# A change to a kernel

A Trainium2 kernel in raw Bass. Each change is traced through the code before it is run; then its result is given, and at the end why.

## The inputs

From the reference program:

~~~python
D_MODEL = 1024
BATCH = 1
SEQ = 512
DEPTH = 1
DEC_BATCH = 1
DEC_SEQ = 2048
PAST_LEN = 128
MIX_WIDTH = D_MODEL
FOURIER_WIDTH = D_MODEL // 2
N_FOURIER_GROUPS = 4
FOURIER_GROUP = FOURIER_WIDTH // N_FOURIER_GROUPS
HEAD_DIM = 64
N_HEADS = (MIX_WIDTH - FOURIER_WIDTH) // HEAD_DIM
N_KV_HEADS = 2
Q_PER_KV = N_HEADS // N_KV_HEADS
ATTN_WIDTH = N_HEADS * HEAD_DIM
KV_WIDTH = N_KV_HEADS * HEAD_DIM
IN_WIDTH = FOURIER_WIDTH + ATTN_WIDTH + 2 * KV_WIDTH
WINDOW = 128
BLOCK = 128
D_FF = 4 * D_MODEL
LN_EPS = 1e-5
DEEPNORM_ALPHA = (2.0 * DEPTH) ** 0.25
DEEPNORM_BETA = (8.0 * DEPTH) ** -0.25
NEG_BIG = -1e30
kernel_name = 'hymba_fnet_swa_alibi_deepnorm_encoder'
_drawn_inputs = setup_inputs
def setup_inputs(seed: int = 0) -> dict:
    key = jax.random.key(seed)
    ks = jax.random.split(key, 16)
    f32 = jnp.float32
    nrm = lambda k, shape, s: jax.random.normal(k, shape, f32) * s
    return {
        'x_prompt': nrm(ks[0], (BATCH, SEQ, D_MODEL), 1.0),
        'x_sample': nrm(ks[1], (DEC_BATCH, DEC_SEQ, D_MODEL), 1.0),
        'ln_emb_g': 1.0 + nrm(ks[2], (D_MODEL,), 0.02),
        'ln_emb_b': nrm(ks[3], (D_MODEL,), 0.02),
        'w_in': nrm(ks[4], (DEPTH, D_MODEL, IN_WIDTH), D_MODEL ** -0.5),
        'w_fourier': nrm(ks[5], (DEPTH, N_FOURIER_GROUPS, FOURIER_GROUP, FOURIER_GROUP), FOURIER_GROUP ** -0.5),
        'sink_logits': nrm(ks[6], (DEPTH, N_HEADS), 0.5),
        'w_out': nrm(ks[7], (DEPTH, MIX_WIDTH, D_MODEL), DEEPNORM_BETA * MIX_WIDTH ** -0.5),
        'ln_mix_g': 1.0 + nrm(ks[8], (DEPTH, D_MODEL), 0.02),
        'ln_mix_b': nrm(ks[9], (DEPTH, D_MODEL), 0.02),
        'w_ff1': nrm(ks[10], (DEPTH, D_MODEL, D_FF), D_MODEL ** -0.5),
        'w_ff2': nrm(ks[11], (DEPTH, D_FF, D_MODEL), DEEPNORM_BETA * D_FF ** -0.5),
        'ln_ffn_g': 1.0 + nrm(ks[12], (DEPTH, D_MODEL), 0.02),
        'ln_ffn_b': nrm(ks[13], (DEPTH, D_MODEL), 0.02),
    }
def setup_inputs(seed=0):
    import zlib
    import numpy as np
    out = dict(_drawn_inputs(seed))
    spreads = {}
    factors = {'ln_emb_b': 2.796,
     'sink_logits': 8.0,
     'ln_mix_g': 7.653,
     'ln_mix_b': 7.287,
     'ln_ffn_g': 8.284,
     'ln_ffn_b': 7.924}
    for name, (base, spread) in spreads.items():
        noise = np.random.default_rng([zlib.crc32(name.encode()), seed]).standard_normal(out[name].shape)
        drawn = base * np.exp(spread * noise) if base else spread * noise
        out[name] = __import__('jax').numpy.asarray(drawn.astype(out[name].dtype))
    for name, factor in factors.items():
        out[name] = (out[name] * factor).astype(out[name].dtype)
    return out
~~~

## The kernel

This version passes the check below. Parts that the changes do not touch are left out, as marked.

~~~python
import itertools
import math
from contextlib import ExitStack
import numpy as np
import concourse.bass as bass
from concourse import mybir
F32 = mybir.dt.float32
F32R = mybir.dt.float32r
ACT = mybir.ActivationFunctionType
ALU = mybir.AluOpType
P = 128
D = 1024
KT = D // P
SEQS = ((0, 512), (512, 2048))
TOK = sum(s for _, s in SEQS)
GRP = 512
NG = TOK // GRP
TPG = GRP // P
NT = TOK // P
FOUR = 512
NFG = 4
FOURIER_HALF = P // 2
HD = 64
NH = 8
# ... lines 25 to 29 left out
FROW = VROW + NKV * HD
UNITS = IN_W // P
# ... lines 32 to 34 left out
QSCALE = -1.0 / math.sqrt(HD)
# ... lines 36 to 49 left out
def split_mm(tensor, out, w_hi, w_lo, m_hi, m_lo, first, last, again=False):
# ... lines 51 to 56 left out
class Phase:
    def __init__(self, nc, ctx, phase, held):
        self.nc, self.ctx, self.phase, self.held, self.used = nc, ctx, phase, held, []
# ... lines 60 to 64 left out
    def sb(self, name, shape, dt=F32):
        return self.ctx.enter_context(self.nc.sbuf_tensor(f"{self.phase}_{name}", shape, dt))
    def ps(self, name, shape):
        return self.ctx.enter_context(self.nc.psum_tensor(f"{self.phase}_{name}", shape, F32))
    def sem(self, name):
        self.used.append(self.nc.alloc_semaphore(f"{self.phase}_{name}"))
        return self.used[-1]
# ... lines 72 to 78 stand in the diff
        al = Phase(nc, ctx, "a", held)
        x_nrm = place[:, 0:TPG * D].rearrange("p (j c) -> p j c", j=TPG)
        xg_own, gain, shift = (place[:, (TPG + i) * D:(TPG + i + 1) * D] for i in range(3))
        w_raw = place[:, (TPG + 3) * D:]
# ... lines 83 to 89 left out
        stage = al.sb("stage", [P, 4, GRP])
# ... lines 91 to 96 left out
        bank = al.ps("bank", [P, 8, 512])
# ... lines 98 to 105 left out
        x_ld, x_free = al.sems("x_ld", TPG), al.sem("x_free")
        stats_done, var_done, rstd_done = al.sem("stats_done"), al.sem("var_done"), al.sem("rstd_done")
        xn_ready = al.sem("xn_ready")
# ... lines 109 to 121 stand in the diff
            return len(range(s, UNITS, 4))
        block = al.block()
        @block.sync
        def _(sp):
# ... lines 126 to 146 left out
            def store_sums(g, j):
                sp.wait_ge(quad_done, 4 * g + j + 1)
                sp.sem_inc(passed, 1)
                sp.dma_start(t_d[bass.ds((4 * g + j) * P, P), :].rearrange("p (b c) -> p b c", b=4),
                             quad[:, j % 2, :, :]).then_inc(t_st[j % 2], 16)
# ... lines 152 to 155 left out
            def store_up(p):
                sp.wait_ge(quad_done, 4 * (NG - 1) + p + 1)
# ... lines 158 to 164 stand in the diff
                if more:
# ... lines 166 to 208 stand in the diff
                for j in range(TPG):
                    pool.wait_ge(x_free, (g - 1) * TPG + j + 1)
                    pool.dma_start(x_in[:, j, :], x[bass.ds(g * GRP + j * P, P), :]).then_inc(x_ld[j], 16)
# ... lines 212 to 231 left out
        def _(dve):
# ... lines 233 to 334 left out
            for i, (raw, hi, lo) in enumerate(first_tables):
# ... lines 336 to 338 left out
                dve.wait_ge(t_raw_ld[i], 16)
                dve.tensor_copy(hi, raw)
                dve.drain()
# ... lines 342 to 348 stand in the diff
                act.sem_inc(stage_st[s], 16)
            for j in range(TPG):
                act.sem_inc(xn_st[j], 16)
# ... lines 352 to 363 left out
            def body(g, first):
                early = 3 if first else KT
                if first:
                    for k in range(early):
                        w_high_rest(k)
                for k in range(KT):
                    act.wait_ge(turned, g * KT + KT + k + 1)
                    act.copy(xt_hi[:, k, :], bank[:, k, :]).then_inc(xt_hi_done, 1)
                if first:
                    for k in range(KT):
# ... lines 374 to 384 stand in the diff
                body(g, False)
        @block.tensor
        def _(pe):
            pe.sem_inc(turned, KT)
            pe.wait_ge(ident_in, 16)
            def body(g, first):
# ... lines 391 to 398 left out
                else:
                    pe.wait_ge(xn_ready, g * TPG + TPG)
                    for k in range(KT):
                        pe.wait_ge(stage_done, g * UNITS + (k + 9 if k < UNITS - 8 else k + 1))
                        for j in range(TPG):
# ... lines 404 to 419 stand in the diff
                                      xt_lo[:, k, :], k == 0, k == KT - 1)
                    mm.then_inc(proj_done, 1)
# ... lines 422 to 425 left out
    q, half = n // 4, n // 2
# ... lines 427 to 430 left out
    first, middle = (u[:, :, at] if len(u.shape) == 3 else u[:, at:at + 1] for at in (0, size // 2))
# ... lines 432 to 435 left out
def fold_short(dve, u_short, half_fold, ends, bias):
    size = SEQS[0][1]
    halves = half_fold.rearrange("p h (i s) -> p h i s", i=4)
    parts = ((slice(0, 2), ALU.subtract), (slice(2, 4), ALU.add))
    for tiles, op in parts:
        for h, (a, b, _) in enumerate(half_sums(u_short[:, tiles, :], size, op)):
            dve.tensor_tensor(halves[:, h, tiles, :], a, b, op)
    end_terms(dve, ends, bias, 0, u_short[:, 2:4, :], size)
    dve.drain()
    to = u_short.rearrange("p i t -> p (i t)")[:, 0:1024].rearrange("p (k i s) -> p k i s", k=2, i=4)
# ... lines 446 to 454 stand in the diff
    EVEN = COUNT * STEP
# ... lines 456 to 466 left out
    ENDS = {0: 0, 3: 2, 4: 3, 5: 4, 6: 5}
    with ExitStack() as ctx:
        al = Phase(nc, ctx, "b", held)
        chan, wf, in_ld = mixing
# ... lines 471 to 477 stand in the diff
        u_left = al.sb("u_left", [P, LONG + SHORT])
# ... lines 479 to 488 stand in the diff
        U_LD = {"sine0": 32, "sine1": 32, "left_short": 64, "left": 64, "cosine0": 16, "cosine1": 16}
        turned, z_hi_done, z_split = al.sem("turned"), al.sem("z_hi_done"), al.sem("z_split")
        mix_made, mix_done = al.sem("mix_made"), al.sem("mix_done")
# ... lines 492 to 500 stand in the diff
        def y_read(n, part):
            return ([(y_act, 2 * n + part + 1)] if n in BY_ACT else []) + (
# ... lines 503 to 506 left out
        def _(sp):
            tok0, size = SEQS[1]
            tok, tok_short = slice(tok0, tok0 + size), slice(SEQS[0][0], SEQS[0][0] + SHORT)
            def rows(at, count, cols):
                return proj_d[FROW + at:FROW + at + count, cols]
            def load_sines(i, u, loaded):
                for half in range(2):
                    sp.dma_start(u[half * HD:(half + 1) * HD, :], rows(FOUR // 2 + i * P + (1 - half) * HD, HD, tok)
                                 ).then_inc(loaded, 16)
            def load_left(cols, at, loaded):
                for g in range(NFG):
# ... lines 518 to 532 stand in the diff
            sp.wait_ge(short_act, NFG)
            sp.wait_ge(short_dve, NFG)
            sp.dma_start(heads_d[0:FOUR, tok_short].rearrange("(g c) t -> c g t", c=P),
                         out[0].rearrange("p (g t) -> p g t", t=SHORT)).then_inc(out_st[0], 16)
            for g in range(NFG):
# ... lines 538 to 549 stand in the diff
        @block.vector
        def _(dve):
            def fold(n):
                dve.wait_ge(u_ld[n], U_LD[units[n]])
                size = SHORT if is_short(n) else LONG
                q, u = size // 4, place[n][:, 0:size]
                cosine = not units[n].startswith("sine")
                dve.drain()
                for h, (a, b, op) in enumerate(half_sums(u, size, ALU.add if cosine else ALU.subtract)):
                    dve.tensor_tensor(half_fold[:, h, 0:q], a, b, op)
                if cosine:
                    end_terms(dve, ends, bias, ENDS[n], u, size)
                dve.drain()
                for kind in range(2):
                    dve.tensor_tensor(folds(n)[:, kind, :], half_fold[:, 0, 0:q], half_fold[:, 1, 0:q],
                                      ALU.add if cosine == (kind == 0) else ALU.subtract).then_inc(fold_done, 1)
            def table_low(i):
                hi, lo = tables[2 + i]
                dve.wait_ge(t_hi_done, i + 1)
                dve.tensor_tensor(lo, raw_tables[i], hi.bitcast(F32), ALU.subtract).then_inc(t_split, 1)
# ... lines 570 to 607 left out
            def mirrored_long(g):
# ... lines 609 to 615 stand in the diff
                                ).then_inc(long_dve, 1)
# ... lines 617 to 625 stand in the diff
            for n in range(2, N - 1):
                fold(n + 1)
# ... lines 628 to 635 left out
        def _(act):
# ... lines 637 to 639 left out
            def z_high(n):
                w = folds(n).shape[2]
                if n >= 2:
                    act.wait_ge(summed, 2 * (n - 1))
                for kind in range(2):
# ... lines 645 to 650 stand in the diff
# ... lines 651 to 693 left out
            def straight_long(g):
# ... lines 695 to 701 stand in the diff
                act.wait_ge(mixed_long, 2 * i + 2)
# ... lines 703 to 710 stand in the diff
            z_high(3)
# ... lines 712 to 722 left out
        def _(pe):
            def turn(n):
                if n:
# ... lines 726 to 733 stand in the diff
            def sums(n, part):
                if n > 1 or n and part:
                    for sem, count in y_read(n - 1, part):
# ... lines 737 to 801 left out
            for n in range(N):
# ... lines 803 to 808 left out
# ... lines 809 to 815 stand in the diff
    PT_BACK = (2, 2, 5, 3, 3, 3, 3, 3)
    with ExitStack() as ctx:
        al = Phase(nc, ctx, "c", held)
        k_raw, vt_raw, q_raw, snk, k_ld, v_ld, q_ld, snk_in = operands
        bias = al.sb("bias", [P, NH, 3 * P])
        ka = al.sb("ka", [P, NKV, TOK], F32R)
        kb = al.sb("kb", [P, NKV, TOK], F32R)
# ... lines 823 to 828 stand in the diff
        den = al.sb("den", [P, 2, NH])
        rden = al.sb("rden", [P, 2, NH])
# ... lines 831 to 837 stand in the diff
        pv = al.ps("pv", [P, 2, NH, HD])
# ... lines 839 to 844 left out
# ... lines 845 to 851 stand in the diff
        lasts = [(t + s) // P - 1 for t, s in SEQS]
# ... lines 853 to 880 left out
            def body(b, s, kbs, nxt):
                for h in range(NH):
                    before(b, s, h, nxt)
                    step(b, s, h, kbs, nxt)
# ... lines 885 to 889 left out
        passed, passed_pool, passed_dve = al.sem("passed"), al.sem("passed_pool"), al.sem("passed_dve")
        heads_v = heads_d[FOUR:, :].rearrange("(k p) t -> p k t", p=P)
        @block.sync
        def _(sp):
            sp.dma_start(bias[:], bias_d).then_inc(bias_in, 16)
            load_w_out(sp)
            def store(b, s, kbs, nxt):
                sp.wait_ge(ot_done, b + 1)
# ... lines 898 to 905 stand in the diff
                wait(pool, q_split, b - 1)
                load_queries(pool, b, s)
# ... lines 908 to 915 left out
            def body(b, s, kbs, nxt):
                if not isinstance(b, int) or b + 2 < NB:
                    load_q(b + 2, s)
# ... lines 919 to 924 stand in the diff
        def _(dve):
# ... lines 926 to 944 left out
            def denominators(b, s):
                dve.wait_ge(sink_exp, b + 1)
                dve.tensor_tensor(den[:, s, :], esum[:, s, :], esink[:, s, :], ALU.add)
                dve.drain()
                dve.reciprocal(rden[:, s, :], den[:, s, :])
# ... lines 950 to 955 stand in the diff
                                  ).then_inc(o_nrm_done, 1)
            def sink_minus_max(b, s):
                dve.drain()
# ... lines 959 to 1084 left out
    chan = np.zeros((P, NFG, 2, P))
    for g in range(NFG):
        c = np.array(fourier_channels(g))
        ends = c == 0
# ... lines 1089 to 1110 left out
def mix_rows(n):
# ... lines 1112 to 1119 stand in the diff
        yg = place2[:, 2 * D + 4 * P:4 * D + 4 * P].rearrange("p (s c) -> p s c", s=2)
        w_hi = al.sb("w_hi", [P, KT, D], F32R)
        w_lo = al.sb("w_lo", [P, KT, D], F32R)
        h_raw, xn, h_ld, xn_ld = first_tiles
        h_hi = al.sb("h_hi", [P, 2, KT, P], F32R)
# ... lines 1125 to 1131 stand in the diff
        mv = al.sb("mv", [P, 2, 2])
# ... lines 1133 to 1139 left out
        mix_done, y_done = al.sem("mix_done"), al.sem("y_done")
# ... lines 1141 to 1147 stand in the diff
        @block.sync
        def _(sp):
            sp.dma_start(gain, ln_g.partition_broadcast(P)).then_inc(const_in, 16)
            sp.dma_start(shift, ln_b.partition_broadcast(P)).then_inc(const_in, 16)
            for n in range(NT):
# ... lines 1153 to 1158 left out
                if n == 13:
                    load_w_first(sp)
            sp.wait_ge(mixed_done, NT // 2)
# ... lines 1162 to 1168 stand in the diff
                pool.wait_ge(h_split, n - 1)
                pool.dma_start(h_raw[:, n % 2, :, :], heads_v[:, :, mix_rows(n)]).then_inc(h_ld[n % 2], 16)
# ... lines 1171 to 1179 left out
                                   ).then_inc(rstd_done, 1)
# ... lines 1181 to 1186 stand in the diff
# ... lines 1187 to 1225 left out
        def _(dve):
# ... lines 1227 to 1230 left out
                                  ALU.subtract).then_inc(h_split, 1)
# ... lines 1232 to 1237 stand in the diff
                    add = dve.scalar_tensor_tensor(y[:, s, cols], xn[:, s, cols], ALPHA, mix[:, s, h, :],
# ... lines 1239 to 1282 left out
        def _(pe):
# ... lines 1284 to 1310 left out
            for n in range(2, NT):
                product(n)
# ... lines 1313 to 1319 stand in the diff
    BANK = {"P1": 0, "P2": 0, "P6": 1, "P7": 1, "P5": 2, "P3": 2, "P4": 3}
    with ExitStack() as ctx:
        al = Phase(nc, ctx, "u", held)
        x_hi = al.sb("x_hi", [P, NPROD, 4, 4, P], F32R)
        x_first, w_raw, x_first_ld, w_ld, (p1, u3, c22, h, h_sum) = first
        NFIRST = len(x_first_ld)
# ... lines 1326 to 1334 left out
        bank = al.ps("bank", [P, 2, 4, 512])
        x_ld = [*x_first_ld, *al.sems("x_ld", NPROD - NFIRST)]
# ... lines 1337 to 1347 left out
        passed = al.sem("passed")
        block = al.block()
        LAST = len(UP_GROUPS) - 1
# ... lines 1351 to 1381 left out
            def store_sums(g, n, p):
                size, col = UP_GROUPS[g][1], first_pair(g) * P
                sp.wait_ge(h_summed, n + 2)
                sp.sem_inc(passed, 1)
                sp.dma_start(h_d[3:7, bass.ds(p * P, P), col:col + size].rearrange("s p c -> p s c"),
                             h_sum[:, :, 0:size]).then_inc(h_sum_st, 16)
            def body(g, p, s, start, end):
                n = g * NP + p
                sp.wait_ge(wb_split, n + 1)
                sp.sem_inc(passed, 1)
                if (g or start) and not end:
                    load_w_sums(p + 1)
                elif end and g < LAST:
                    if g == 0:
                        sp.wait_ge(w_sum_st, 16 * (NP - 2))
                    load_w_sums(0)
                if not end:
                    if not (g == LAST and isinstance(p, int) and p == NP - 2):
                        load_w(n + 2, s, 0 if isinstance(p, int) and p == NP - 2 else p + 2)
                    else:
                        sp.wait_ge(h_st[11], 16 * (NP + 1))
                        load_down(sp, s)
                elif g < LAST:
                    load_w(n + 2, s, 1)
                else:
                    load_down(sp, s)
                if not start:
                    store_sums(g, n - 1, p - 1)
                elif g:
                    store_sums(g - 1, n - 1, NP - 1)
                for c in (11, 22, 21):
                    store_h(g, n, c, p)
                    if c == 11 and g == 0 and not start and not end:
                        store_w_sums(n + 1, p + 1)
            load_w_sums(0)
            pairs(sp, body)
        @block.gpsimd
# ... lines 1419 to 1424 stand in the diff
                    pool.dma_start(x_slot(x_lo, g, j), xb_d[q:first_pair(g + 1), :, j, :].rearrange("q p c -> p q c")
                                   ).then_inc(x_ld[j], 16)
# ... lines 1427 to 1523 left out
        def _(act):
# ... lines 1525 to 1591 left out
            for c in c_read:
                act.sem_inc(c_read[c], 1)
                if c != 12:
                    act.sem_inc(h_st[c], 16)
            act.sem_inc(h_summed, 1)
# ... lines 1597 to 1602 stand in the diff
            pairs(act, body)
# ... lines 1604 to 1661 left out
    LAST = len(UP_GROUPS) - 1
# ... lines 1663 to 1668 left out
        al = Phase(nc, ctx, "e", held)
# ... lines 1670 to 1685 left out
        bank = al.ps("bank", [P, 2, 4, 512])
        const_in, const_set = al.sem("const_in"), al.sem("const_set")
        h, h_sum, h_st, h_sum_st = last_pair
# ... lines 1689 to 1894 left out
def build(nc, d, s, y):
    held = []
    with ExitStack() as ctx:
        ident = ctx.enter_context(nc.sbuf_tensor("ac_ident", [P, P], F32))
        snk = ctx.enter_context(nc.sbuf_tensor("c_snk", [P, NH], F32))
        ctx.enter_context(nc.sbuf_tensor("pad", [P, 24], F32))
        vt_raw = ctx.enter_context(nc.sbuf_tensor("c_vt_raw", [P, TOK], F32))
        wf = vt_raw[:, 0:NFG * P].rearrange("p (g d) -> p g d", d=P)
        chan = vt_raw[:, NFG * P:3 * NFG * P].rearrange("p (g i r) -> p g i r", i=2, r=P)
        q_raw = ctx.enter_context(nc.sbuf_tensor("c_q_raw", [P, 2, NH, P], F32))
        k_raw = ctx.enter_context(nc.sbuf_tensor("c_k_raw", [P, NKV, TOK], F32))
        u_short = q_raw[:].rearrange("p s h t -> p (s h t)").rearrange("p (i t) -> p i t", t=SEQS[0][1])
        u_short_ld = nc.alloc_semaphore("b_u_short_ld")
        wide = [d[f"table{i}"].shape[1] for i in range(2)]
        keys_flat = k_raw[:].rearrange("p v t -> p (v t)")
        long_raw = [keys_flat[:, i * wide[1]:(i + 1) * wide[1]] for i in range(2)]
        table_raw = [keys_flat[:, 2 * wide[1]:2 * wide[1] + wide[0]], *long_raw, *long_raw]
        t_raw_ld = [nc.alloc_semaphore(f"b_t_raw_ld{i}") for i in range(5)]
        in_ld, snk_in, v_ld = (nc.alloc_semaphore(name) for name in ("b_in_ld", "c_snk_in", "c_v_ld"))
        k_ld = [nc.alloc_semaphore(f"c_k_ld{g}") for g in range(NG)]
# ... lines 1915 to 1918 left out
        def load_short_unit(sp):
            tok = slice(SEQS[0][0], SEQS[0][0] + SEQS[0][1])
            sines = s["proj"][FROW + FOUR // 2:FROW + FOUR, tok].rearrange("(i c) t -> c i t", c=P)
            for half in range(2):
                sp.dma_start(u_short[half * HD:(half + 1) * HD, 0:2, :], sines[(1 - half) * HD:(2 - half) * HD, :, :]
# ... lines 1924 to 1929 stand in the diff
        with ExitStack() as over:
            for i, width in enumerate((wide[0], wide[1], wide[1])):
                if i == 2:
                    at = 2 * (wide[0] + wide[1])
                    rest = over.enter_context(nc.sbuf_tensor("b_folding", [P, (TPG + 3) * D - at], F32))
                tile = over.enter_context(nc.sbuf_tensor(f"b_table{i}", [P, 2, width], F32R))
                split_tables.append((tile[:, 0, :], tile[:, 1, :]))
        half_fold = rest[:, 0:1024].rearrange("p (h s) -> p h s", h=2)
        ends, bias = (rest[:, 1024 + i * 12:1036 + i * 12].rearrange("p (e k) -> p e k", k=2) for i in range(2))
        parts = ctx.enter_context(ExitStack())
        place_ab = parts.enter_context(nc.sbuf_tensor("ab_place", [P, (TPG + 3) * D + 4 * IN_W], F32))
# ... lines 1941 to 1950 stand in the diff
                    tok = slice(g * GRP, (g + 1) * GRP)
# ... lines 1952 to 1956 left out
            def load_queries(pool, b, slot=None):
                slot = b if slot is None else slot
# ... lines 1959 to 1966 stand in the diff
            keys = k_raw[:].rearrange("p v t -> p (v t)")
            w_raw = [tile.rearrange("p (b c) -> p b c", b=4) for tile in (
# ... lines 1969 to 1972 left out
# ... lines 1973 to 1978 stand in the diff
                                 ).then_inc(w_ld[p], 16)
            def load_x_first(pool):
# ... lines 1981 to 1983 left out
            with ExitStack() as mixing:
# ... lines 1985 to 1994 left out
                def load_w_out(sp):
                    for k in range(KT):
# ... lines 1997 to 2005 stand in the diff
            raw_first = [tile.rearrange("p b c -> p (b c)")[:, half * D:(half + 1) * D] for tile in w_raw for half in range(2)]
# ... lines 2007 to 2013 stand in the diff
# ... lines 2014 to 2039 left out
~~~

## The check

Each version is built for the chip and then run in the instruction-level simulator with its race detector on. The run must end, and the outputs must be finite and agree with the reference within bounds. A version can fail by a data race, a semaphore race, a deadlock, NaN or inf, wrong values, a read of memory that it has not written, or a refusal by the build. The simulator fills memory that was never written with NaN and refuses most reads of bytes that still belong to an earlier tile.

## Change 1, to the kernel above

~~~diff
--- before.py
+++ after.py
@@ -72,7 +72,7 @@
     def sems(self, name, n):
         return [self.sem(f"{name}{i}") for i in range(n)]
 def embed_project(nc, held, x, ln_g, ln_b, w_in, ident, ident_d, xn_d, proj_d, w2_d, t_d, w1_d, ws_d, k_raw, place, load_mixing,
-                  load_short_unit, load_table, short_parts):
+                  load_short_unit, load_sine_unit, load_table, stage_st, short_parts):
     FC = 3 * P
     REST = IN_W - FC
     with ExitStack() as ctx:
@@ -109,13 +109,15 @@
         xn_st = al.sems("xn_st", TPG)
         turned, xt_hi_done, xt_done = al.sem("turned"), al.sem("xt_hi_done"), al.sem("xt_done")
         proj_done, stage_done = al.sem("proj_done"), al.sem("stage_done")
-        stage_st = al.sems("stage_st", 4)
         quad_ld, quad_done, t_st = al.sems("quad_ld", 2), al.sem("quad_done"), al.sems("t_st", 2)
         quad = w_raw[:, 0:2 * 4 * 512].rearrange("p (s b c) -> p s b c", s=2, b=4)
         passed = al.sem("passed")
-        first_tables, u_short, u_short_ld, t_raw_ld, (half_fold, ends, bias) = short_parts
-        tables_split = al.sem("tables_split")
+        first_tables, u_short, u_short_ld, u_sine, sine_folds, u_sine_ld, t_raw_ld, (half_fold, ends, bias) = short_parts
+        tables_split, short_folded = al.sem("tables_split"), al.sem("short_folded")
         PLAIN = FROW - FC
+        def order(first):
+            sines = FROW // P + 2
+            return list(range(UNITS)) if first else [sines, sines + 1, *range(FROW // P, sines), *range(FROW // P)]
         def folded(k):
             return xg[k // 2 % 2][:, k % 2 * FOUR:(k % 2 + 1) * FOUR]
         def uses(s):
@@ -158,7 +160,7 @@
                 to = ws_d[p * P:(p + 1) * P, :].rearrange("p (l h c) -> p l h c", l=2, h=2)
                 for h in range(2):
                     sp.dma_start(to[:, :, 1 - h, :], quad[:, p, 2 * h:2 * h + 2, :]).then_inc(t_st[p], 16)
-            def body(g, more):
+            def body(g, more, first=False):
                 for j in range(TPG):
                     sp.wait_ge(xn_ready, g * TPG + j + 1)
                     sp.dma_start(xn_d[bass.ds(g * GRP + j * P, P), :], x_nrm[:, j, :]).then_inc(xn_st[j], 16)
@@ -166,43 +168,48 @@
                     load_quad(g, 0)
                     load_quad(g, 1)
                 else:
+                    for slot in range(4):
+                        sp.wait_ge(stage_st[slot], uses(slot) * 16 + 16)
+                    load_short_unit(sp)
                     for i in range(3):
                         load_table(sp, i)
                     load_up(0)
                     load_up(1)
-                for m in (1, 0, *range(2, UNITS)):
-                    if m:
-                        sp.wait_ge(stage_done, g * UNITS + UNITS + m + 1)
-                    sp.dma_start(proj_d[m * P:(m + 1) * P, bass.ds(g * GRP, GRP)], stage[:, m % 4, :]
-                                 ).then_inc(stage_st[m % 4], 16)
-                    if not more and m == 2:
-                        for slot in range(4):
-                            sp.wait_ge(stage_st[slot], uses(slot) * 16 + 16)
-                        load_short_unit(sp)
-                    if not more and m in (6, UNITS - 1):
-                        i = 3 if m == 6 else 4
-                        sp.wait_ge(tables_split, i - 1)
-                        load_table(sp, i)
-                    if more and m in (5, UNITS - 1):
-                        for j in (0, 1) if m == 5 else (2, 3):
-                            store_sums(g, j)
-                    if not more and m == 5:
+                rows = order(first)
+                for i in (1, 0, *range(2, UNITS)):
+                    m = rows[i]
+                    if i:
+                        sp.wait_ge(stage_done, g * UNITS + UNITS + i + 1)
+                        sp.sem_inc(passed, 1)
+                    sp.dma_start(proj_d[m * P:(m + 1) * P, bass.ds(g * GRP, GRP)], stage[:, i % 4, :]
+                                 ).then_inc(stage_st[i % 4], 16)
+                    if not more and i == 3:
                         store_up(0)
                         store_up(1)
-                    if more and m == 5:
+                    if not more and i in (4, 7):
+                        table = 3 if i == 4 else 4
+                        sp.wait_ge(tables_split, table - 1)
+                        load_table(sp, table)
+                    if not more and i == 5:
+                        sp.wait_ge(stage_st[0], 16 * (uses(0) * (NG - 1) + 2))
+                        sp.wait_ge(short_folded, 1)
+                        load_sine_unit(sp)
+                    if more and i in (5, UNITS - 1):
+                        for j in (0, 1) if i == 5 else (2, 3):
+                            store_sums(g, j)
+                    if more and i == 5:
                         load_quad(g, 2)
                         load_quad(g, 3)
             sp.wait_ge(w_split, 2 * KT)
             sp.wait_ge(w_folded, KT)
-            with sp.Fori(0, NG - 1) as g:
+            body(0, True, True)
+            with sp.Fori(1, NG - 1) as g:
                 body(g, True)
             body(NG - 1, False)
             for s in range(2):
                 sp.wait_ge(t_st[s], 16 * (2 * (NG - 1) + 3))
             for j in range(TPG):
                 sp.wait_ge(xn_st[j], 16 * (NG + 1))
-            for s in range(4):
-                sp.wait_ge(stage_st[s], 16 * (uses(s) * NG + 1))
         @block.gpsimd
         def _(pool):
             def load_x(g):
@@ -342,7 +349,9 @@
                 dve.tensor_tensor(lo, raw, hi.bitcast(F32), ALU.subtract).then_inc(tables_split, 1)
                 if i == 1:
                     dve.wait_ge(u_short_ld, 48)
-                    fold_short(dve, u_short, half_fold, ends, bias)
+                    fold_short(dve, u_short, half_fold, ends, bias).then_inc(short_folded, 1)
+            dve.wait_ge(u_sine_ld, 64)
+            fold_sine(dve, u_sine, half_fold, sine_folds)
         @block.scalar
         def _(act):
             for s in range(4):
@@ -374,11 +383,11 @@
                         w_high_four(k)
                         if k + early < KT:
                             w_high_rest(k + early)
-                for m in range(UNITS):
-                    act.wait_ge(proj_done, g * UNITS + m + 1)
-                    act.wait_ge(stage_st[m % 4], g * (16 * uses(m % 4)) + (m // 4) * 16 + 16)
+                for i, m in enumerate(order(first)):
+                    act.wait_ge(proj_done, g * UNITS + i + 1)
+                    act.wait_ge(stage_st[i % 4], g * (16 * uses(i % 4)) + (i // 4) * 16 + 16)
                     is_q = m < KROW // P
-                    act.mul(stage[:, m % 4, :], bank[:, m % 8, :], QSCALE if is_q else 1.0
+                    act.mul(stage[:, i % 4, :], bank[:, i % 8, :], QSCALE if is_q else 1.0
                             ).then_inc(stage_done, 1)
             body(0, True)
             with act.Fori(1, NG) as g:
@@ -404,16 +413,16 @@
                             mm = pe.transpose(bank[:, k, j * P:(j + 1) * P], x_nrm[:, j, k * P:(k + 1) * P],
                                               ident[:])
                         mm.then_inc(turned, 1)
-                for m in range(UNITS):
-                    out = bank[:, m % 8, :]
-                    if m >= 8:
-                        pe.wait_ge(stage_done, g * UNITS + UNITS + m - 7)
+                for i, m in enumerate(order(first)):
+                    out = bank[:, i % 8, :]
+                    if i >= 8:
+                        pe.wait_ge(stage_done, g * UNITS + UNITS + i - 7)
                     for k in range(KT):
                         if first and m in (0, FC // P):
                             pe.wait_ge(w_split, (KT if m else 0) + k + 1)
                         if first and m == FROW // P:
                             pe.wait_ge(w_four_split, k + 1)
-                        if m == 0:
+                        if i == 0:
                             pe.wait_ge(xt_done, g * KT + k + 1)
                         cols = slice(m * P, (m + 1) * P)
                         mm = split_mm(pe, out, w_hi[:, k, cols], w_lo[:, k, cols], xt_hi[:, k, :],
@@ -446,9 +455,19 @@
     for kind in range(2):
         for tiles, op in parts:
             op = op if kind == 0 else {ALU.add: ALU.subtract, ALU.subtract: ALU.add}[op]
-            dve.tensor_tensor(to[:, kind, tiles, :], halves[:, 0, tiles, :], halves[:, 1, tiles, :], op)
-def fourier(nc, held, proj_d, mixing, ident, u_short, short_table, tables, raw_tables, t_ld, folding, heads_d, load_keys_values,
-            load_queries):
+            last = dve.tensor_tensor(to[:, kind, tiles, :], halves[:, 0, tiles, :], halves[:, 1, tiles, :], op)
+    return last
+def fold_sine(dve, u, half_fold, to):
+    q = SEQS[1][1] // 4
+    low, high = u
+    dve.drain()
+    dve.tensor_tensor(half_fold[:, 0, :], low[:, 1:q + 1], high[:, 2 * q - 1:q - 1:-1], ALU.subtract)
+    dve.tensor_tensor(half_fold[:, 1, :], low[:, 2 * q - 1:q - 1:-1], high[:, 1:q + 1], ALU.subtract)
+    dve.drain()
+    for kind in range(2):
+        dve.tensor_tensor(to[:, kind, :], half_fold[:, 0, :], half_fold[:, 1, :], ALU.add if kind else ALU.subtract)
+def fourier(nc, held, proj_d, mixing, ident, u_short, sine_folds, short_table, tables, raw_tables, t_ld, folding, heads_d, stage_st,
+            out_st, load_keys_values, load_queries):
     SHORT, LONG = (size for _, size in SEQS)
     ODD, HALF = 512, LONG // 8
     COUNT, WIDE, STEP = even_columns(LONG)
@@ -471,7 +490,6 @@
         half_fold, ends, bias = folding
         t_last = al.sb("t_last", [P, 2, 2, W], F32R)
         tables = [*tables, *((t_last[:, i, 0, :], t_last[:, i, 1, :]) for i in range(2))]
-        heads_more = [al.sb(f"heads{i}", [P, LONG]) for i in range(2)]
         z_hi = al.sb("z_hi", [P, 2, 2, 512], F32R)
         z_lo = al.sb("z_lo", [P, 2, 2, 512], F32R)
         u_a, u_b = al.sb("u_a", [P, LONG]), al.sb("u_b", [P, LONG])
@@ -479,10 +497,11 @@
         y_short = al.sb("y_short", [P, NFG, EVEN0 + ODD0])
         y_long = al.sb("y_long", [P, NFG, EVEN + ODD])
         mix = al.sb("mix", [P, NFG, 2, P])
+        heads_more = [al.sb(f"heads{i}", [P, LONG]) for i in range(2)]
         bank = al.ps("bank", [P, 8, 512])
         u_cos0, u_flat = u_short, u_short.rearrange("p i t -> p (i t)")
-        place = [u_flat, u_a[:], u_b[:], u_left[:, LONG:], u_left[:, 0:LONG], u_flat, u_a[:]]
-        out = [heads_more[0][:], heads_more[1][:], u_b[:], u_left[:, 0:LONG], heads_more[0][:]]
+        place = [u_flat, None, u_b[:], u_left[:, LONG:], u_left[:, 0:LONG], u_flat, u_a[:]]
+        out = [heads_more[0][:], u_b[:], u_left[:, 0:LONG], heads_more[0][:], heads_more[1][:]]
         t_hi_done, t_split = al.sem("t_hi_done"), al.sem("t_split")
         left_zero, fold_done = al.sem("left_zero"), al.sem("fold_done")
         u_ld = [None, *al.sems("u_ld", N - 1)]
@@ -492,9 +511,12 @@
         summed, y_act, y_dve, y_zero = al.sem("summed"), al.sem("y_act"), al.sem("y_dve"), al.sem("y_zero")
         mixed_short, short_act, short_dve = al.sem("mixed_short"), al.sem("short_act"), al.sem("short_dve")
         mixed_long, long_act, long_dve = al.sem("mixed_long"), al.sem("long_act"), al.sem("long_dve")
-        out_st = al.sems("out_st", 5)
         block = al.block()
+        def stores(slot):
+            return 16 * (len(range(slot, UNITS, 4)) * NG + 1)
         def folds(n):
+            if n == 1:
+                return sine_folds
             return place[n][:, 0:2 * (ODD0 if units[n] == "left_short" else 512)].rearrange("p (k s) -> p k s", k=2)
         def is_short(n):
             return units[n] in ("short", "left_short")
@@ -518,15 +540,17 @@
                     slot = 0 if g < 2 else 32
                     sp.dma_start(u_left[LEFT_ROW[g]:LEFT_ROW[g] + 1, at:at + cols.stop - cols.start],
                                  rows(FOUR // 2 + g * HD + slot, 1, cols)).then_inc(loaded, 16)
-            load_sines(0, u_a, u_ld[1])
+            for slot in range(4):
+                sp.wait_ge(stage_st[slot], stores(slot) - 32)
             load_sines(1, u_b, u_ld[2])
             sp.wait_ge(left_zero, 1)
             load_left(tok_short, LONG, u_ld[3])
             load_left(tok, 0, u_ld[4])
-            sp.wait_ge(turned, 2 * 0 + 2)
+            sp.dma_start(u_a[:], rows(P, P, tok)).then_inc(u_ld[6], 16)
+            sp.wait_ge(turned, 2 * 1 + 2)
             sp.dma_start(u_flat, rows(0, P, tok)).then_inc(u_ld[5], 16)
-            sp.wait_ge(turned, 2 * 1 + 2)
-            sp.dma_start(u_a[:], rows(P, P, tok)).then_inc(u_ld[6], 16)
+            for slot in range(4):
+                sp.wait_ge(stage_st[slot], stores(slot))
             sp.wait_ge(mix_made, 2)
             sp.wait_ge(t_split, 2)
             load_keys_values(sp)
@@ -538,12 +562,14 @@
                 sp.wait_ge(long_act, 2 * g + 2)
                 sp.wait_ge(long_dve, 2 * g + 2)
                 sp.dma_start(heads_d[g * P:(g + 1) * P, tok], out[1 + g]).then_inc(out_st[1 + g], 16)
-            for slot in range(5):
+            for slot in range(4):
                 sp.wait_ge(out_st[slot], 16)
         @block.gpsimd
         def _(pool):
             pool.memset(u_left[:], 0.0).then_inc(left_zero, 1)
             pool.memset(y_short[:, :, WIDE0:EVEN0], 0.0).then_inc(y_zero, 1)
+            for slot in range(4):
+                pool.wait_ge(stage_st[slot], stores(slot))
             pool.wait_ge(turned, 2 * 5 + 2)
             for b in range(2):
                 load_queries(pool, b)
@@ -609,7 +635,7 @@
                 i, to = 2 * g + 1, out[1 + g]
                 b = mix_bank(i)
                 dve.wait_ge(mixed_long, 2 * i + 1)
-                if g == 3:
+                if g == 2:
                     dve.wait_ge(out_st[0], 16)
                 dve.tensor_copy(to[:, LONG - 2:LONG - 2 * WIDE:-2], bank[:, b, 1:WIDE])
                 dve.tensor_copy(to[:, LONG - 2 * WIDE:LONG // 2:-2], bank[:, b + 1, 0:LONG // 4 - WIDE]
@@ -617,9 +643,8 @@
                 dve.wait_ge(mixed_long, 2 * i + 2)
                 dve.tensor_copy(to[:, LONG - 1:LONG // 2:-2], bank[:, b + 2, 0:ODD]).then_inc(long_dve, 1)
             z_low(0)
-            fold(1)
+            table_low(0)
             z_low(1)
-            table_low(0)
             table_low(1)
             take_cosines_short()
             fold(2)
@@ -645,6 +670,8 @@
                     act.wait_ge(turned, 2 * n + kind + 1)
                     act.copy(z_hi[:, n % 2, kind, 0:w], bank[:, kind, 0:w]).then_inc(z_hi_done, 1)
             def copy_mix():
+                for slot in range(4):
+                    act.wait_ge(stage_st[slot], stores(slot))
                 for i in range(2):
                     act.wait_ge(mix_made, i + 1)
                     act.copy(mix[:, 2 * i:2 * i + 2, :, :].rearrange("p g m d -> p (g m d)"), bank[:, 5 + i, :]
@@ -695,7 +722,7 @@
                 i, to = 2 * g, out[1 + g]
                 b = mix_bank(i)
                 act.wait_ge(mixed_long, 2 * i + 1)
-                if g == 3:
+                if g == 2:
                     act.wait_ge(out_st[0], 16)
                 act.copy(to[:, 0:2 * WIDE - 1:2], bank[:, b, 0:WIDE])
                 act.copy(to[:, 2 * WIDE:LONG // 2 + 1:2], bank[:, b + 1, 0:LONG // 4 + 1 - WIDE]).then_inc(long_act, 1)
@@ -703,8 +730,8 @@
                 act.copy(to[:, 1:LONG // 2:2], bank[:, b + 2, 0:ODD]).then_inc(long_act, 1)
             z_high(0)
             table_high(0)
+            z_high(1)
             table_high(1)
-            z_high(1)
             take_sines_short()
             z_high(2)
             take_sines(1)
@@ -726,8 +753,8 @@
                     pe.wait_ge(z_split, 2 * n)
                 count = folds(n).shape[2] // P
                 for kind in range(2):
-                    if n:
-                        pe.wait_ge(fold_done, 2 * (n - 1) + kind + 1)
+                    if n > 1:
+                        pe.wait_ge(fold_done, 2 * (n - 2) + kind + 1)
                     for i in range(count):
                         mm = pe.transpose(bank[:, kind, i * P:(i + 1) * P], folds(n)[:, kind, i * P:(i + 1) * P], ident[:])
                     mm.then_inc(turned, 1)
@@ -809,7 +836,7 @@
                 if n == 5:
                     mix_short()
             mix_long()
-def attend(nc, held, bias_d, ident, operands, load_queries, heads_d, load_w_out, load_first_heads):
+def attend(nc, held, bias_d, ident, operands, load_queries, heads_d, fourier_st, ot_st, load_w_out, load_first_heads):
     AHEAD = {"scores": 6, "bias": 5, "exp": 4, "turn": 3, "high": 2, "rest": 1, "values": 0}
     NB = NT
     PT_BANK = (0, 1, 2, 0, 1, 2, 0, 1)
@@ -823,6 +850,7 @@
         v_rows = al.sb("v_rows", [P, NB, NKV, HD])
         qs = al.sb("qs", [P, 2, NH, P], F32R)
         prob = al.sb("prob", [P, 4, 3 * P])
+        neg_sink = al.sb("neg_sink", [P, NH])
         nmax = al.sb("nmax", [P, 2, NH])
         esink = al.sb("esink", [P, 2, NH])
         esum = al.sb("esum", [P, 2, NH])
@@ -831,7 +859,6 @@
         p_t = al.sb("p_t", [P, 4, 3 * P])
         o_nrm = al.sb("o_nrm", [P, 2, NH, HD])
         ot = al.sb("ot", [P, 2, 4, P])
-        neg_sink = al.sb("neg_sink", [P, NH])
         sc = al.ps("sc", [P, 2, 512])
         pt = al.ps("pt", [P, 3, 512])
         tr = al.ps("tr", [P, 4, P])
@@ -845,7 +872,7 @@
         pt_done, p_t_done = al.sem("pt_done"), al.sem("p_t_done")
         pv_done, sink_arg, sink_exp = al.sem("pv_done"), al.sem("sink_arg"), al.sem("sink_exp")
         o_nrm_done = al.sem("o_nrm_done")
-        tr_done, ot_done, ot_st = al.sem("tr_done"), al.sem("ot_done"), al.sems("ot_st", 2)
+        tr_done, ot_done = al.sem("tr_done"), al.sem("ot_done")
         block = al.block()
         FIRST, MID, LAST = (1, 2), (0, 1, 2), (0, 1)
         firsts = [t // P for t, _ in SEQS]
@@ -898,8 +925,6 @@
                 sp.sem_inc(passed, 1)
                 sp.dma_start(heads_v[:, :, bass.ds(b * P, P)], ot[:, s, :, :]).then_inc(ot_st[s], 16)
             blocks(sp, store)
-            for s in range(2):
-                sp.wait_ge(ot_st[s], 16 * (NB // 2))
         @block.gpsimd
         def _(pool):
             def load_q(b, s):
@@ -919,6 +944,7 @@
                 if not isinstance(b, int) or b + 2 < NB:
                     round_q(b + 2, s)
             blocks(pool, body)
+            pool.wait_ge(fourier_st, 16)
             pool.wait_ge(ot_st[0], 16 * 3)
             load_first_heads(pool)
         @block.vector
@@ -950,6 +976,8 @@
                 dve.drain()
             def normalise(b, s):
                 wait(dve, tr_done, b - 1)
+                if isinstance(b, int) and b == 0:
+                    dve.wait_ge(fourier_st, 16)
                 dve.wait_ge(pv_done, b * NH + NH)
                 dve.tensor_tensor(o_nrm[:, s, :, :], pv[:, s, :, :],
                                   rden[:, s, :].unsqueeze(2).to_broadcast([P, NH, HD]), ALU.mult
@@ -1112,8 +1140,8 @@
     g, q, half = pair_of(n // 2)[0], pair_of(n // 2)[1], n % 2
     tok0 = UP_GROUPS[g][0] + half * UP_GROUPS[g][1] + q * P
     return slice(tok0, tok0 + P)
-def mix_out(nc, held, xn_d, heads_d, ln_g, ln_b, ident, place, place2, w_ld, x1_d, xb_d, first_tiles, load_x_first,
-            load_w_first):
+def mix_out(nc, held, xn_d, heads_d, ln_g, ln_b, ident, place, place2, w_ld, x1_d, xb_d, first_tiles, ot_st, mixed_st,
+            load_x_first, load_w_first):
     with ExitStack() as ctx:
         al = Phase(nc, ctx, "d", held)
         gain, shift, b12 = place2[:, 0:D], place2[:, D:2 * D], place2[:, 2 * D:2 * D + 4 * P]
@@ -1125,7 +1153,7 @@
         h_lo = al.sb("h_lo", [P, 2, KT, P], F32R)
         y = al.sb("y", [P, 2, D])
         x1 = al.sb("x1", [P, 2, D])
-        mixed = place[:, 0:2 * 7 * 4 * P].rearrange("p (s j c) -> p s j c", s=2, j=7)
+        mixed = place[:, KT * D - 2 * 7 * 4 * P:].rearrange("p (s j c) -> p s j c", s=2, j=7)
         eps = al.sb("eps", [P, 1])
         mhalf = al.sb("mhalf", [P, 1])
         stats = al.sb("stats", [P, 2, 2, 6])
@@ -1141,7 +1169,6 @@
         stats_done, var_done, rstd_done = al.sem("stats_done"), al.sem("var_done"), al.sem("rstd_done")
         x1_done, x1_st = al.sem("x1_done"), al.sems("x1_st", 2)
         turned, quarters_done, mixed_done = al.sem("turned"), al.sem("quarters_done"), al.sem("mixed_done")
-        mixed_st = al.sems("mixed_st", 2)
         heads_v = heads_d.rearrange("(k p) t -> p k t", p=P)
         w_raw = [place[:, k * D:(k + 1) * D] for k in range(KT)]
         block = al.block()
@@ -1162,7 +1189,7 @@
             sp.dma_start(xb_d[NT // 2 - 1], mixed[:, (NT // 2 - 1) % 2, :, :]).then_inc(mixed_st[(NT // 2 - 1) % 2], 16)
             for s in range(2):
                 sp.wait_ge(x1_st[s], 16 * (NT // 2))
-                sp.wait_ge(mixed_st[s], 16 * (NT // 4))
+            sp.wait_ge(mixed_st[0], 16 * (NT // 4))
         @block.gpsimd
         def _(pool):
             def load_heads(n):
@@ -1181,6 +1208,8 @@
             pool.memset(eps[:], EPS).then_inc(const_set, 1)
             pool.memset(mhalf[:], -0.5).then_inc(const_set, 1)
             pool.wait_ge(const_set, 2)
+            for s in range(2):
+                pool.wait_ge(ot_st[s], 16 * (NT // 2))
             for n in range(NT):
                 if n + 2 < NT:
                     load_heads(n + 2)
@@ -1232,6 +1261,9 @@
             def norm(n):
                 s = n % 2
                 dve.wait_ge(mix_done, n + 1)
+                if n == 0:
+                    for slot in range(2):
+                        dve.wait_ge(ot_st[slot], 16 * (NT // 2))
                 dve.wait_ge(xn_ld[s], 16 * (n // 2 + 1))
                 for h in range(2):
                     cols = slice(h * 512, (h + 1) * 512)
@@ -1313,7 +1345,7 @@
                 transpose(n - 2)
             transpose(NT - 2)
             transpose(NT - 1)
-def mlp_up(nc, held, xb_d, w1_d, ws_d, h_d, first, h_st, h_sum_st, load_down):
+def mlp_up(nc, held, xb_d, w1_d, ws_d, h_d, first, xb_st, h_st, h_sum_st, load_down):
     NP = FF // (2 * P)
     NPROD = len(UP_ORDER)
     W_SLOT = {"A11": (0, 0), "A12": (0, 1), "S1": (0, 2), "S2": (0, 3), "A22": (1, 0), "S3": (1, 1), "S4": (1, 2)}
@@ -1419,6 +1451,8 @@
         def _(pool):
             for g in range(len(UP_GROUPS)):
                 q = first_pair(g)
+                if g == LAST:
+                    pool.wait_ge(xb_st, 16 * (NT // 4))
                 for j in range(0 if g else NFIRST, NPROD):
                     if g:
                         pool.wait_ge(prod_done, (g * NP - 1) * NPROD + j + 1)
@@ -1597,6 +1631,7 @@
             act.sem_inc(h_sum_st, 16)
             x_high(0, 1)
             wa_high_sum(0, 0, 0)
+            act.wait_ge(xb_st, 16 * (NT // 4))
             x_high(0, 2)
             wb_high(0, 0)
             x_high(0, 3)
@@ -1924,6 +1959,18 @@
                              ).then_inc(u_short_ld, 16)
             sp.dma_start(u_short[:, 2:4, :], s["proj"][FROW:FROW + FOUR // 2, tok].rearrange("(i c) t -> c i t", c=P)
                          ).then_inc(u_short_ld, 16)
+        u_sine_ld = nc.alloc_semaphore("b_u_sine_ld")
+        stage_st = [nc.alloc_semaphore(f"a_stage_st{slot}") for slot in range(4)]
+        queries_flat = q_raw[:].rearrange("p s h t -> p (s h t)")
+        u_sine = (queries_flat[:, 1024:2048], vt_raw[:, TOK - 1024:TOK])
+        sine_folds = queries_flat[:, 1024:2048].rearrange("p (k s) -> p k s", k=2)
+        def load_sine_unit(sp):
+            for half in range(2):
+                for part in range(2):
+                    tok = SEQS[1][0] + part * 1024
+                    sp.dma_start(u_sine[part][half * HD:(half + 1) * HD, :],
+                                 s["proj"][FROW + FOUR // 2 + (1 - half) * HD:FROW + FOUR // 2 + (2 - half) * HD, tok:tok + 1024]
+                                 ).then_inc(u_sine_ld, 16)
         def load_table(sp, i):
             sp.dma_start(table_raw[i], d["table1"][(i - 1) * P:i * P, :] if i else d["table0"]).then_inc(t_raw_ld[i], 16)
         split_tables = []
@@ -1941,10 +1988,11 @@
         folding = (half_fold, ends, bias)
         first_tables = [(raw, *split) for raw, split in zip(table_raw, split_tables)]
         embed_project(nc, held, d["x"], d["ln_emb_g"], d["ln_emb_b"], d["w_in"], ident, d["ident"], s["x_norm"], s["proj"],
-                      d["w_ff2"], s["t"], d["w_ff1"], s["ws"], k_raw, place_ab, load_mixing, load_short_unit, load_table,
-                      (first_tables, u_short, u_short_ld, t_raw_ld, folding))
+                      d["w_ff2"], s["t"], d["w_ff1"], s["ws"], k_raw, place_ab, load_mixing, load_short_unit, load_sine_unit, load_table,
+                      stage_st, (first_tables, u_short, u_short_ld, u_sine, sine_folds, u_sine_ld, t_raw_ld, folding))
         with ExitStack() as stages:
             q_ld = [nc.alloc_semaphore(f"c_q_ld{slot}") for slot in range(2)]
+            out_st = [nc.alloc_semaphore(f"b_out_st{i}") for i in range(5)]
             q_view = s["proj"][0:KROW, :].rearrange("(h d) t -> d h t", d=HD)
             def load_keys_values(sp):
                 for g in range(NG):
@@ -1959,8 +2007,8 @@
                 for half in range(2):
                     pool.dma_start(q_raw[half * HD:(half + 1) * HD, slot, :, :], q_view[:, :, bass.ds(b * P, P)]
                                    ).then_inc(q_ld[slot], 16)
-            fourier(nc, held, s["proj"], (chan, wf, in_ld), ident, u_short, split_tables[0], split_tables[1:], long_raw,
-                    t_raw_ld[3:], folding, s["heads"], load_keys_values, load_queries)
+            fourier(nc, held, s["proj"], (chan, wf, in_ld), ident, u_short, sine_folds, split_tables[0], split_tables[1:], long_raw,
+                    t_raw_ld[3:], folding, s["heads"], stage_st, out_st, load_keys_values, load_queries)
             parts.close()
             x_more = stages.enter_context(nc.sbuf_tensor("u_x_first", [P, 3, 4 * 512], F32))
             x_first = [x_more[:, j, :] for j in range(3)]
@@ -1973,6 +2021,8 @@
             x_ld = [nc.alloc_semaphore(f"u_x_first_ld{j}") for j in range(3)]
             w_ld = [nc.alloc_semaphore(f"u_w_ld{slot}") for slot in range(2)]
             w_out_ld = [nc.alloc_semaphore(f"d_w_ld{k}") for k in range(KT)]
+            ot_st = [nc.alloc_semaphore(f"c_ot_st{slot}") for slot in range(2)]
+            mixed_st = [nc.alloc_semaphore(f"d_mixed_st{slot}") for slot in range(2)]
             def load_w_first(sp):
                 for p in range(2):
                     sp.dma_start(w_raw[p], d["w_ff1"][p * P:(p + 1) * P, :].rearrange("p (b c) -> p b c", b=4)
@@ -1997,9 +2047,9 @@
                         sp.dma_start(place[:, k * D:(k + 1) * D], d["w_out"][k * P:(k + 1) * P, :]
                                      ).then_inc(w_out_ld[k], 16)
                 attend(nc, held, d["bias"], ident, (k_raw, vt_raw, q_raw, snk, k_ld, v_ld, q_ld, snk_in), load_queries,
-                       s["heads"], load_w_out, load_first_heads)
+                       s["heads"], out_st[4], ot_st, load_w_out, load_first_heads)
                 mix_out(nc, held, s["x_norm"], s["heads"], d["ln_mix_g"], d["ln_mix_b"], ident, place, keys, w_out_ld,
-                        s["x1"], s["xb"], (h_raw, xn, h_ld, xn_ld), load_x_first, load_w_first)
+                        s["x1"], s["xb"], (h_raw, xn, h_ld, xn_ld), ot_st, mixed_st, load_x_first, load_w_first)
             h_st = {c: nc.alloc_semaphore(f"u_h{c}_st") for c in (11, 21, 22)}
             h_sum_st = nc.alloc_semaphore("u_h_sum_st")
             op_ld = [nc.alloc_semaphore(f"e_op_ld{slot}") for slot in range(8)]
@@ -2007,7 +2057,7 @@
             def load_down(sp, slot):
                 for n in (2 * slot, 2 * slot + 1):
                     load_step(sp, (0, 0, n), raw_first[n], op_ld[n], s["h"], d["w_ff2"], s["t"])
-            mlp_up(nc, held, s["xb"], d["w_ff1"], s["ws"], s["h"], (x_first, w_raw, x_ld, w_ld, small), h_st, h_sum_st,
+            mlp_up(nc, held, s["xb"], d["w_ff1"], s["ws"], s["h"], (x_first, w_raw, x_ld, w_ld, small), mixed_st[1], h_st, h_sum_st,
                    load_down)
         mlp_down(nc, held, s["x1"], s["h"], d["w_ff2"], s["t"], d["ln_ffn_g"], d["ln_ffn_b"], y, raw_first, op_ld,
                  (*small[3:], h_st, h_sum_st))
~~~

### Trace

1. The hunks, in order.
 - `embed_project` takes `load_sine_unit` and `stage_st`, and drops its own `stage_st`. It gains `short_folded` and `order(first)`.
 - SP's store loop: rows by `order`, stage slot `i % 4`, moved table loads, a new sine load, removed final `stage_st` waits, a peeled group 0.
 - DVE: `short_folded` increment and `fold_sine`. ACT: loop over `order`, slot `i % 4`. PE: loop over `order`, bank `i % 8`.
 - `fourier`: unit 1 comes pre-folded, `place` has `None` for it, `out` is permuted, `stage_st` waits are added, fold counts and engine orders shift.
 - `attend`, `mix_out`, `mlp_up`: store semaphores waited later, `neg_sink` and `mixed` moved. `build`: new semaphores and `u_sine` views.

2. Sizes. `IN_W` is 512 + 512 + 256 = 1280, so `UNITS` = 10. The rows run queries 0-511, keys 512-639, values 640-767, Fourier from 768, so `FROW // P` = 6. There are NG = 5 groups. `order(True)` is 0..9. `order(False)` has `sines` = 8 and gives [8, 9, 6, 7, 0, 1, 2, 3, 4, 5]. `uses` gives 3, 3, 2, 2.

3. SP store loop. Does the stage slot agree with the ACT writer? ACT writes `stage[:, i % 4, :]` after `stage_st[i % 4]` reaches `g * (16 * uses(i % 4)) + (i // 4) * 16 + 16`. SP stores that same slot to row tile `rows[i]` and increments the same semaphore. For g = 1, i = 0: 48 + 16 = 64, which is the initial 16 plus three stores of group 0. For i = 4: 80. For i = 9, slot 1: 48 + 32 + 16 = 96. Slots and rows agree on this side.

4. SP store order (1, 0, 2, ...). Item 1 waits for `stage_done` at least 10g + 12, so item 0 is staged as well and needs no wait of its own. Correct for both orders.

5. Sine load. In group 4, `stage_st[0]` must reach 16 * (3 * 4 + 2) = 224: initial 16, twelve stores of groups 0-3, then item 0. Item 0 in the last group is m = 8, rows 1024-1151, exactly the rows `load_sine_unit` reads. In groups 1-3 the same row tile also uses slot 0. ACT waits for item 0's store before filling item 4, so item 4 cannot supply the count early. SP also waits for `short_folded`.
 `fold_short` writes q_raw columns 0:1024, and the increment is on its last DVE operation. The sine destination is q_raw 1024:2048 and vt_raw 1536:2560. `chan` and `wf` occupy vt_raw 0:1536, so there is no overlap.

6. `fold_sine`: q = 512. `1:513` and `1023:511:-1` each have 512 elements. Both reads of `low` precede a drain, and the result then overwrites it. Shapes and order hold.

7. PE side of projection. PE uses `out = bank[:, i % 8, :]` and, for i at least 8, waits `stage_done` at g * 10 + 10 + i - 7. The offset 10 matches SP's count. For i = 8 this waits for the ACT operation of item 0; for i = 9, item 1. So the wait assumes that the reader of bank `i % 8` is item i - 8.

8. ACT side: `act.wait_ge(proj_done, g * UNITS + i + 1)` and then `act.mul(stage[:, i % 4, :], bank[:, m % 8, :], ...)`. The stage index became i, but the bank index is still m. Is m % 8 equal to i % 8?
 - Group 0: m = i, identical.
 - Group 1, i = 0, m = 8: bank 0 for both. i = 1, m = 9: bank 1 for both.
 - i = 2, m = 6: PE wrote bank 2, ACT reads bank 6. i = 3, m = 7: PE bank 3, ACT bank 7.
 - i = 4, m = 0: PE bank 4, ACT bank 0. i = 5, m = 1: PE bank 5, ACT bank 1. i = 6, m = 2: PE bank 6, ACT bank 2.
 - i = 9, m = 5: PE bank 1, ACT bank 5.
 The two engines disagree from the third item of every group after the first.

9. Does anything order ACT's early read of bank 6 against PE's write there? ACT reads it once `proj_done` is 10g + 3. PE writes bank 6 at i = 6, and the only projection wait it meets between i = 2 and i = 6 is `xt_done` at i = 0 or the first-group split waits, none of which concerns `stage_done`. Thus ACT's item 2 read and PE's item 6 matmuls are unordered.
 At i = 8, PE rewrites bank 0 after only item 0's `stage_done`, while ACT item 4 reads bank 0: again no order. The next group's transposes likewise wait on counts such as `g * UNITS + (k + 9 if k < UNITS - 8 else k + 1)`. For k = 2 that covers item 2, though ACT now reads bank 2 at item 6.
 The Trainium skill's PSUM page says a TensorE write and a ScalarE access in one bank and quadrant must be guarded by a semaphore. These pairs cover all 128 partitions of the same bank.

10. Could the data simply be wrong without a race? At item 2, bank 6 still holds transposed activations, so values would also be wrong. The race is present in the ordering itself, in group 1, well before any output comparison. NaN is unlikely, because bank 6 was written by transposes.

11. Earlier stops. In group 0 the paths are consistent. The new `short_folded` wait sits in the last group, and DVE reaches it through tables 0 and 1, both requested before the stores. Table 3 waits for `tables_split` 2, table 4 for 3, so no cycle shows there. The new semaphores are allocated before use, and the new DVE operations have SBUF operands only. No build refusal is visible.

12. Later places, briefly. `fourier` turns unit 1 from `sine_folds` without a fold count, consistent with `2 * (n - 2)` for n > 1. `out[1]` is `u_b` and the `out_st[0]` wait moves from g = 3 to g = 2, where `out[3]` is `heads_more[0]`, matching. Left-out lines keep the other reuse orders undecided.

13. Weighing: the certain fault is `bank[:, m % 8, :]` on ACT against `bank[:, i % 8, :]` on PE. It first matters in group 1, with unordered PSUM access that the detector should report before the wrong projection rows reach the comparison. The forecast is a data race, with wrong values as the second possibility.

Verdict before the run: it fails with a data race (chance of passing: 3 in 100).

### Result

The version passed the check.

## Why change 1 passed

A near version failed with a data race:

~~~text
RaceCondition: Single-core race (core 0)
WRITE(c_k_raw) without proper synchronization with prior op WRITE(c_k_raw) that updates b_t_raw_ld3 to 16, but this WRITE only waited on b_t_raw_ld3 >= 0. Both are SDMA packets (numbered per (queue, engine) ring, over the whole run, in the order their producers registered them): prior is packets on HWDGE queue of SP (qSPDynamicHW) engines 0,1,2,3,4,5,6,7,8,9,10,11,12,13,14,15 (#135 on engine 0); current is packets on HWDGE queue of SP (qSPDynamicHW) engines 0,1,2,3,4,5,6,7,8,9,10,11,12,13,14,15 (#143 on engine 0): same ring (engine 0), but no packet from #135 up to (not including) #143 carries [cut]
[cut]
~~~

From that version to this one:

~~~diff
--- before.py
+++ after.py
@@ -188,6 +188,7 @@
                         store_up(1)
                     if not more and i in (4, 7):
-                        sp.wait_ge(tables_split, i // 4 + 1)
-                        load_table(sp, i // 4 + 2)
+                        table = 3 if i == 4 else 4
+                        sp.wait_ge(tables_split, table - 1)
+                        load_table(sp, table)
                     if not more and i == 5:
                         sp.wait_ge(stage_st[0], 16 * (uses(0) * (NG - 1) + 2))
~~~

The easiest place to break is the two late table loads. In `table_raw`, entries 3 and 4 reuse the `long_raw` areas of entries 1 and 2. The branch `i in (4, 7)` therefore needs two different tables and two different waits.

Here `table = 3 if i == 4 else 4` with `sp.wait_ge(tables_split, table - 1)` gives table 3 after count 2 and table 4 after count 3. DVE increments `tables_split` on the `tensor_tensor` that reads `raw` for the low part, after the `tensor_copy` and a drain. So count 2 means table 1's area has been read, and count 3 means table 2's has.

The near version used `i // 4 + 1` and `i // 4 + 2`. Both 4 // 4 and 7 // 4 are 1, so both trips waited for 2 and loaded table 3. The second DMA rewrote the same `c_k_raw` bytes without waiting for the first on `b_t_raw_ld3`. That is the message: the prior write brings it to 16, the new one waited on `>= 0`. Table 4 would never have been loaded; what follows from that is not run.

The deciding rule is in the message and agrees with the Trainium skill's DMA page: one ring does not order two DMAs that write the same bytes; a wait on the first's completion semaphore does.

The reordered projection holds too: PE writes, and ACT reads, `bank[:, i % 8, :]`.

On a chip. No chip run of this version is shown, and a pass in the simulator leaves that open.

The trace in hindsight. Step 8 went wrong. It quoted the ACT operand as `bank[:, m % 8, :]`, which is the removed line. The added line is `act.mul(stage[:, i % 4, :], bank[:, i % 8, :], ...)`, so ACT and PE use the same bank at every item. Reading the plus line of that hunk to its end would have shown it.

Steps 9, 10 and 13 rest on the misquotation and fall with it. With `i % 8` the waits fit. At i = 8 PE waits for item 0, the reader of bank 0, and at i = 9 for item 1. In group 1 the transposes wait for 19, 20 and 13 at k = 0, 1 and 2. After the initial 10, these are nine, ten and three items of group 0, whose last readers of banks 0, 1 and 2 are items 8, 9 and 2.

Step 11 had the correct table waits, 2 and 3, but tested them only for a cycle. It did not ask whether tables 3 and 4 overwrite areas still being read.

To carry over. When a loop is reordered and its index splits into position and row, compare the added lines of every engine for slot and bank, and evaluate any index arithmetic at each trip that takes the branch, here i = 4 and i = 7.
